# A change to a kernel

A Trainium2 kernel in Tile. Each change is traced through the code before it is run; then its result is given, and at the end why.

## The inputs

From the reference program:

~~~python
D_MODEL = 1024
BATCH = 1
SEQ = 1024
DEPTH = 1
FOX_HEADS = 8
FOX_DIM = 64
FOX_W = FOX_HEADS * FOX_DIM
DSA_HEADS = 8
DSA_DIM = 64
DSA_W = DSA_HEADS * DSA_DIM
IDX_HEADS = 8
IDX_DIM = 64
TOPK_MAX = 256
D_FF = 2816
QB = 128
ALPHA = (2.0 * DEPTH) ** 0.25
BETA = (8.0 * DEPTH) ** -0.25
LN_EPS = 1e-5
NEG_INF = -1e30
IDX_SCALE = (IDX_HEADS ** -0.5) * (IDX_DIM ** -0.5)
IN_WIDTHS = (FOX_W, FOX_W, FOX_W, FOX_HEADS,
             DSA_W, DSA_W, DSA_W, IDX_HEADS * IDX_DIM, IDX_DIM, IDX_HEADS,
             D_MODEL, D_MODEL)
IN_SCALES = (1.0, 1.0, BETA, 1.0,
             1.0, 1.0, BETA, 1.0, 1.0, 1.0,
             1.0, 1.0)
N_IN = sum(IN_WIDTHS)
kernel_name = "fox_dsa_gated_hybrid_deepnorm"
_drawn_inputs = setup_inputs
def setup_inputs(seed: int = 0) -> dict:
    key = jax.random.key(seed)
    keys = jax.random.split(key, 32)
    f32 = jnp.float32
    def nrm(k, shape, fan_in, scale=1.0):
        return jax.random.normal(k, shape, f32) * (scale * fan_in ** -0.5)
    x = jax.random.normal(keys[0], (BATCH, SEQ, D_MODEL), f32)
    in_keys = jax.random.split(keys[1], len(IN_WIDTHS))
    w_in = jnp.concatenate(
        [nrm(kk, (DEPTH, D_MODEL, w), D_MODEL, s)
         for kk, w, s in zip(in_keys, IN_WIDTHS, IN_SCALES)], axis=-1)
    b_forget = jax.random.uniform(keys[2], (DEPTH, FOX_HEADS), f32, 1.0, 6.0)
    w_branch_a = nrm(keys[3], (DEPTH, FOX_W, D_MODEL), FOX_W)
    w_branch_b = nrm(keys[4], (DEPTH, DSA_W, D_MODEL), DSA_W)
    w_out = nrm(keys[5], (DEPTH, D_MODEL, D_MODEL), D_MODEL, BETA)
    ln1_g = 1.0 + 0.02 * jax.random.normal(keys[6], (DEPTH, D_MODEL), f32)
    ln1_b = 0.02 * jax.random.normal(keys[7], (DEPTH, D_MODEL), f32)
    w_ffn_in = nrm(keys[8], (DEPTH, D_MODEL, 2 * D_FF), D_MODEL, BETA)
    w_ffn_out = nrm(keys[9], (DEPTH, D_FF, D_MODEL), D_FF, BETA)
    ln2_g = 1.0 + 0.02 * jax.random.normal(keys[10], (DEPTH, D_MODEL), f32)
    ln2_b = 0.02 * jax.random.normal(keys[11], (DEPTH, D_MODEL), f32)
    return {"x": x, "w_in": w_in, "b_forget": b_forget,
            "w_branch_a": w_branch_a, "w_branch_b": w_branch_b, "w_out": w_out,
            "ln1_g": ln1_g, "ln1_b": ln1_b,
            "w_ffn_in": w_ffn_in, "w_ffn_out": w_ffn_out,
            "ln2_g": ln2_g, "ln2_b": ln2_b}
def setup_inputs(seed=0):
    import zlib
    import numpy as np
    out = dict(_drawn_inputs(seed))
    spreads = {}
    factors = {'ln1_g': 2.732, 'ln1_b': 2.854, 'ln2_g': 2.926, 'ln2_b': 2.83}
    for name, (base, spread) in spreads.items():
        noise = np.random.default_rng([zlib.crc32(name.encode()), seed]).standard_normal(out[name].shape)
        drawn = base * np.exp(spread * noise) if base else spread * noise
        out[name] = __import__('jax').numpy.asarray(drawn.astype(out[name].dtype))
    for name, factor in factors.items():
        out[name] = (out[name] * factor).astype(out[name].dtype)
    return out
~~~

## The kernel

This version passes the check below.

~~~python
from contextlib import ExitStack
from itertools import chain
import concourse.bass as bass
import concourse.tile as tile
from concourse import mybir
from concourse._compat import with_exitstack
F32 = mybir.dt.float32
F32R = mybir.dt.float32r
BF = mybir.dt.bfloat16
I32 = mybir.dt.int32
AF = mybir.ActivationFunctionType
OP = mybir.AluOpType
AX = mybir.AxisListType
PS = bass.MemoryType.PSUM
DR = bass.MemoryType.DRAM
L = 1024
D = 1024
KT = 8
H = 8
NB = 8
FC = 22
ALPHA = 2.0 ** 0.25
LN_EPS = 1e-5
NEG = -1e30
SENT = -3e38
BIG = 2.0 ** 100
TOPK = 256
IDXT = 7
LAG = 2
W = (1, 1, 1, 1)
PW = 512
BIS = ((7, 6, 5),)
IDX_SCALE = (8 ** -0.5) * (64 ** -0.5)
NMM, NT = 2, 2
AHEAD, LASTC = 4, 6
NG = (1, 1, 2, 2, 2, 2, 2, 4)
ORDER = (3, 0, 2, 1)
PHB, PLB = 3, 3
A1 = (1, 2, 2, 2)
VD, LEAD, KSEL = 4, 5, 31
C_FQ, C_FK, C_FV, C_DQ, C_DK, C_DV, C_IQ, C_GA, C_GB, C_MISC = 0, 4, 8, 12, 16, 20, 24, 28, 36, 44
@with_exitstack
def trunk_kernel(ctx: ExitStack, tc: tile.TileContext, xT, xn, wt, wbr, wout, wfi, wfo,
                 lnp, bf, alq, alk, out):
    nc = tc.nc
    te, dve, act, pool, sp = nc.tensor, nc.vector, nc.scalar, nc.gpsimd, nc.sync
    def open_pool(name, bufs=1, **kw):
        s = ExitStack()
        p = s.enter_context(tc.tile_pool(name=name, bufs=bufs, reuse_waits="tile", **kw))
        return p, s
    cst, _c = open_pool("cst")
    ctx.enter_context(_c)
    dram, _d = open_pool("dram", space=DR)
    ctx.enter_context(_d)
    wp, _w = open_pool("wp")
    ctx.enter_context(_w)
    xm, _x = open_pool("xm")
    def f(ap):
        return ap.bitcast(F32)
    jp = wp.tile([128, 128], I32, name="jp", tag="wraw", bufs=2)
    pool.iota(jp, pattern=[[1, 128]], base=0, channel_multiplier=-1)
    identf = cst.tile([128, 128], F32, name="identf")
    dve.tensor_scalar(identf, jp, 0.0, None, op0=OP.is_equal)
    identb = cst.tile([128, 128], BF, name="identb")
    dve.tensor_copy(identb, identf)
    cmask = cst.tile([128, 128], BF, name="cmask")
    dve.tensor_scalar(cmask, jp, 0.0, NEG, op0=OP.is_gt, op1=OP.mult)
    sgn = cst.tile([128, 6, 8], F32, name="sgn")
    wab = cst.tile([128, 6, 8], F32, name="wab")
    epsb = cst.tile([128, 1], F32, name="epsb")
    dve.memset(epsb, LN_EPS)
    def load_w(src, hi=None, lo=None):
        raw = wp.tile([128, 1024], F32, name="wraw", tag="wraw", bufs=2)
        sp.dma_start(raw, src)
        if hi is None:
            hi = wp.tile([128, 1024], F32R, name="whi", tag="whi", bufs=2)
            lo = wp.tile([128, 1024], F32R, name="wlo", tag="wlo", bufs=2)
        act.activation(hi, raw, AF.Copy)
        pool.tensor_tensor(lo, raw, f(hi), op=OP.subtract)
        return hi, lo
    def mm3(ps, terms, first=True, last=True):
        n = len(terms)
        for i, (ah, al, bh, bl) in enumerate(terms):
            te.matmul(ps, ah, bh, start=(first and i == 0), stop=False)
            te.matmul(ps, al, bh, start=False, stop=False)
            te.matmul(ps, ah, bl, start=False, stop=(last and i == n - 1))
    XH = [xm.tile([128, KT, 512], F32R, name=f"xh{h}", tag="x", bufs=4) for h in range(2)]
    XL = [xm.tile([128, KT, 512], F32R, name=f"xl{h}", tag="x", bufs=4) for h in range(2)]
    def proj_half(ps, w, half, m=128, c0=0, n=512):
        hi, lo = w
        mm3(ps, [(hi[:, k * 128:k * 128 + m], lo[:, k * 128:k * 128 + m],
                  XH[half][:, k, c0:c0 + n], XL[half][:, k, c0:c0 + n]) for k in range(KT)])
    psA, _psA = open_pool("psA", space=PS)
    def ps_mm():
        return psA.tile([128, 512], F32, name="mm", tag="mm", bufs=NMM)
    def ps_s(nch):
        return psA.tile([128, nch, 512], F32, name="S", tag=f"S{nch}", bufs=1)
    odr = [dram.tile([4, 128, L], F32, name=f"odr{b}") for b in range(2)]
    gdr = [dram.tile([8, 128, L], F32, name=f"gdr{b}") for b in range(2)]
    mdr = dram.tile([8, 128, L], F32, name="mdr")
    fbd = dram.tile([H, 8, L], F32, name="fbd")
    ald = dram.tile([H, 2, L], F32, name="ald")
    alkd = dram.tile([2, L], F32, name="alkd")
    ydr = [dram.tile([128, D], F32, name=f"ydr{t}") for t in range(NB)]
    hdr = [dram.tile([2, 128, 512], F32, name=f"hdr{c}") for c in range(FC)]
    mk, _mk = open_pool("mk")
    SM = {i: mk.tile([128, 128 * (i + 1)], F32, name=f"sm{i}") for i in range(2, 8)}
    stk, _stk = open_pool("stk")
    idx, _idx = open_pool("idx")
    def load_raw(src):
        raw = wp.tile([128, 1024], F32, name="wraw", tag="wraw", bufs=2)
        sp.dma_start(raw, src)
        return raw
    def split_w(raw, eng):
        hi = wp.tile([128, 1024], F32R, name="whi", tag="whi", bufs=2)
        lo = wp.tile([128, 1024], F32R, name="wlo", tag="wlo", bufs=2)
        act.activation(hi, raw, AF.Copy)
        eng.tensor_tensor(lo, raw, f(hi), op=OP.subtract)
        return hi, lo
    rawm = load_raw(wt[C_MISC])
    for h in range(2):
        for k in range(KT):
            xr = idx.tile([128, 512], F32, name="xr", tag=("t4", "r")[k % 2], bufs=(4, 3)[k % 2])
            sp.dma_start(xr, xT[k][:, h * 512:h * 512 + 512])
            act.activation(XH[h][:, k, :], xr, AF.Copy)
            dve.tensor_tensor(XL[h][:, k, :], xr, f(XH[h][:, k, :]), op=OP.subtract)
            if h == 0 and k == 0:
                whm, wlm = split_w(rawm, dve)
        if h == 0:
            raw0 = load_raw(wt[C_IQ])
    ik1 = idx.tile([128, L], F32R, name="ik1")
    ik2 = idx.tile([128, L], F32R, name="ik2")
    iwT = idx.tile([8, L], F32, name="iwT", tag="t4", bufs=4)
    bft = cst.tile([128, 1], F32, name="bft")
    sp.dma_start(bft[32:40], bf)
    z = idx.tile([128, L], F32, name="z", tag="t4", bufs=4)
    for h in range(2):
        s = slice(h * 512, h * 512 + 512)
        ps = ps_mm()
        proj_half(ps, (whm, wlm), h)
        act.activation(ik1[64:128, s], ps[64:128], AF.Copy)
        dve.tensor_tensor(ik2[64:128, s], ps[64:128], f(ik1[64:128, s]), op=OP.subtract)
        act.activation(iwT[0:8, s], ps[0:8], AF.Copy, scale=IDX_SCALE)
        dve.tensor_scalar(z[32:40, s], ps[32:40], bft[32:40], None, op0=OP.add)
    sp.dma_start(f(ik1[0:64]), f(ik1[64:128]))
    sp.dma_start(f(ik2[0:64]), f(ik2[64:128]))
    pw = psA.tile([128, 6, 8], F32, name="pw", tag="T", bufs=NT)
    for b in range(6):
        te.transpose(pw[:, b, :], iwT[0:8, (b + 2) * 128:(b + 3) * 128], identf[0:8, 0:8])
    act.activation(wab, pw, AF.Abs)
    act.activation(sgn, pw, AF.Sign)
    R = slice(32, 40)
    def t4(name):
        return idx.tile([128, L], F32, name=name, tag="t4", bufs=4)
    e = t4("e")
    act.activation(e[R], z[R], AF.Abs)
    act.activation(e[R], e[R], AF.Exp, scale=-1.0)
    u = t4("u")
    dve.tensor_scalar(u[R], e[R], 1.0, None, op0=OP.add)
    ln = t4("ln")
    act.activation(ln[R], u[R], AF.Ln)
    dve.scalar_tensor_tensor(e[R], u[R], 1.0, e[R], op0=OP.subtract, op1=OP.subtract)
    act.activation(u[R], ln[R], AF.Exp, scale=-1.0)
    dve.tensor_tensor(e[R], e[R], u[R], op=OP.mult)
    dve.tensor_tensor(ln[R], ln[R], e[R], op=OP.subtract)
    dve.scalar_tensor_tensor(z[R], z[R], 0.0, ln[R], op0=OP.min, op1=OP.subtract)
    one = idx.tile([128, 128], F32, name="one")
    dve.memset(one, 1.0)
    cs = e
    for b in range(NB):
        s = slice(b * 128, b * 128 + 128)
        dve.tensor_tensor_scan(cs[R, s], one[R], z[R, s], 0.0, op0=OP.mult, op1=OP.add)
    tot = cst.tile([128, NB], F32, name="tot")
    off = cst.tile([128, NB], F32, name="off")
    dve.tensor_copy(tot[R], cs[R].rearrange("p (b t) -> p b t", b=NB)[:, :, 127])
    dve.tensor_tensor_scan(off[R], one[R, :NB], tot[R], 0.0, op0=OP.mult, op1=OP.add)
    dve.tensor_tensor(off[R], off[R], tot[R], op=OP.subtract)
    dve.tensor_tensor(cs[R].rearrange("p (b t) -> p b t", b=NB),
                      cs[R].rearrange("p (b t) -> p b t", b=NB),
                      off[R][:, :, None].to_broadcast([8, NB, 128]), op=OP.add)
    rr = [idx.tile([128, L], F32R, name=f"rr{i}", tag="t4", bufs=4) for i in range(2)]
    act.activation(rr[0][R], cs[R], AF.Copy)
    dve.tensor_tensor(rr[1][R], cs[R], f(rr[0][R]), op=OP.subtract)
    sp.dma_start(fbd[:, 0, :], f(rr[0][R]))
    sp.dma_start(fbd[:, 1, :], f(rr[1][R]))
    r2 = [idx.tile([128, L], F32R, name=f"r2{i}", tag="t4", bufs=4) for i in range(2)]
    for i in range(2):
        act.activation(r2[i][R], f(rr[i][R]), AF.Copy, scale=-1.0)
        sp.dma_start(fbd[:, 6 + i, :], f(r2[i][R]))
    on = idx.tile([128, L], F32R, name="on", tag="t4", bufs=4)
    act.activation(on[R], cs[R], AF.Copy, scale=0.0, bias=1.0)
    for r in (2, 3, 4, 5):
        sp.dma_start(fbd[:, r, :], f(on[R]))
    ar = idx.tile([128, L], F32, name="ar", tag="t4", bufs=4)
    sp.dma_start(ar[0:16], alq)
    sp.dma_start(ar[32:34], alk)
    arr = idx.tile([128, L], F32R, name="arr", tag="t4", bufs=4)
    act.activation(arr[0:16], ar[0:16], AF.Copy)
    act.activation(arr[32:34], ar[32:34], AF.Copy)
    sp.dma_start(ald.rearrange("h r t -> (h r) t"), f(arr[0:16]))
    sp.dma_start(alkd, f(arr[32:34]))
    for c in range(4):
        w = split_w(raw0, pool) if c == 0 else load_w(wt[C_IQ + c])
        iq = [idx.tile([128, 768], F32R, name="iq", tag="iq", bufs=4) for _ in range(2)]
        for q, (half, c0, n, d0) in enumerate(((0, 256, 256, 0), (1, 0, 512, 256))):
            ps = ps_mm()
            proj_half(ps[:, :n], w, half, c0=c0, n=n)
            for a in range(2):
                src = ps[a * 64:a * 64 + 64, :n]
                t = iq[a][:, d0:d0 + n]
                act.activation(t[0:64], src, AF.Copy)
                dve.tensor_tensor(t[64:128], src, f(t[0:64]), op=OP.subtract)
        for a in range(2):
            h = 2 * c + a
            for i in range(2, 8):
                n = 128 * (i + 1)
                nch = 1 if n <= 512 else 2
                m = n // nch
                if nch == 1 and i == 2:
                    S = [psA.tile([128, 512], F32, name="S", tag="O", bufs=1)]
                elif i == IDXT:
                    S = [psA.tile([128, 512], F32, name="S", tag="T", bufs=NT) for _ in range(2)]
                else:
                    S = [ps_s(nch)]
                lq = iq[a][:, (i - 2) * 128:(i - 1) * 128]
                r = idx.tile([128, L], F32, name="r", tag="r", bufs=3)
                rv = r[:, :n].rearrange("p (a b) -> p a b", a=nch)
                for x in range(nch):
                    o = S[x][:, :m] if len(S) == nch == 2 else (S[0][:, x, :m] if nch == 2 or i == 3 else S[0][:, :m])
                    te.matmul(o, lq, ik1[:, x * m:x * m + m], start=True, stop=False)
                    te.matmul(o, lq, ik2[:, x * m:x * m + m], start=False, stop=True)
                    if len(S) == nch:
                        act.activation(rv[:, x], o, AF.Relu, scale=wab[:, i - 2, h:h + 1])
                if len(S) < nch:
                    act.activation(rv, S[0][:, :, :m], AF.Relu, scale=wab[:, i - 2, h:h + 1])
                if h == 0:
                    dve.tensor_scalar(SM[i], r[:, :n], sgn[:, i - 2, h:h + 1], None, op0=OP.mult)
                else:
                    dve.scalar_tensor_tensor(SM[i], r[:, :n], sgn[:, i - 2, h:h + 1], SM[i],
                                             op0=OP.mult, op1=OP.add)
    for i in range(2, 8):
        dg = SM[i][:, i * 128:]
        pool.affine_select(dg, dg, pattern=[[-1, 128]], base=0, channel_multiplier=1,
                           compare_op=OP.is_ge, fill=NEG)
    _idx.close()
    def select_by_max(i):
        for _ in range(TOPK // 8):
            m8 = mk.tile([128, 8], F32, name="m8", tag="m8", bufs=2)
            dve.max(m8, SM[i])
            dve.match_replace(SM[i], m8, SM[i], SENT)
        dve.tensor_scalar(SM[i], SM[i], SENT, -BIG, op0=OP.not_equal, op1=OP.mult)
    def select_by_bisection(blocks, tag):
        nb = len(blocks)
        def st(n, dt=I32):
            return mk.tile([128, nb], dt, name=f"{n}{tag}")
        u, mp, nt, a, u1, v1, t = (st(n) for n in ("u", "mp", "nt", "a", "u1", "v1", "t"))
        s, thr, k = (st(n, F32) for n in ("s", "thr", "k"))
        for x, i in enumerate(blocks):
            dve.memset(thr[:, x:x + 1], float(2 * TOPK - 1 - 128 * (i + 1)))
        def count(bias):
            for x, i in enumerate(blocks):
                j = at.tile([128, L], BF, name="junk", tag="junk", bufs=1)
                act.activation(j[:, :128 * (i + 1)], SM[i], AF.Sign, bias=bias(x), accum_out=s[:, x:x + 1])
            dve.tensor_tensor(a, s, thr, op=OP.is_ge)
        count(lambda x: 0.0)
        dve.tensor_scalar(u, a, 31, None, op0=OP.logical_shift_left)
        dve.tensor_scalar(mp, a, 1, None, op0=OP.subtract)
        dve.tensor_scalar(mp, mp, 0x7FFFFFFF, None, op0=OP.bitwise_and)
        for b in range(30, -1, -1):
            dve.scalar_tensor_tensor(nt, u, 1 << b, mp, op0=OP.bitwise_or, op1=OP.bitwise_xor)
            count(lambda x: f(nt)[:, x:x + 1])
            dve.scalar_tensor_tensor(u, a, b, u, op0=OP.logical_shift_left, op1=OP.bitwise_or)
        dve.tensor_scalar(u1, u, 0xFFFF, None, op0=OP.bitwise_and)
        dve.tensor_scalar(u1, u1, 1, None, op0=OP.add)
        dve.tensor_scalar(t, u, 16, None, op0=OP.logical_shift_right)
        dve.tensor_scalar(v1, u1, 16, None, op0=OP.logical_shift_right)
        dve.tensor_tensor(t, t, v1, op=OP.add)
        dve.tensor_scalar(u1, u1, 0xFFFF, None, op0=OP.bitwise_and)
        dve.scalar_tensor_tensor(u1, t, 16, u1, op0=OP.logical_shift_left, op1=OP.bitwise_or)
        dve.tensor_scalar(mp, mp, -0x80000000, None, op0=OP.bitwise_xor)
        dve.tensor_tensor(v1, u1, mp, op=OP.bitwise_xor)
        for x, i in enumerate(blocks):
            j = at.tile([128, L], BF, name="junk", tag="junk", bufs=1)
            dve.tensor_scalar(j[:, :128 * (i + 1)], SM[i], f(v1)[:, x:x + 1], 0.0, op0=OP.is_ge, op1=OP.add,
                              accum_out=s[:, x:x + 1])
        dve.tensor_scalar(a, s, float(TOPK), None, op0=OP.is_ge)
        dve.tensor_scalar(a, a, 31, 31, op0=OP.logical_shift_left, op1=OP.arith_shift_right)
        dve.tensor_tensor(v1, u, u1, op=OP.bitwise_xor)
        dve.tensor_tensor(v1, v1, a, op=OP.bitwise_and)
        dve.tensor_tensor(v1, v1, u, op=OP.bitwise_xor)
        dve.tensor_tensor(v1, v1, mp, op=OP.bitwise_xor)
        dve.tensor_scalar(t, v1, 0x7FFFFFFF, None, op0=OP.bitwise_and)
        dve.tensor_scalar(k, f(t), 2.0 ** -126, None, op0=OP.is_ge)
        dve.tensor_tensor(k, k, f(v1), op=OP.mult)
        for x, i in enumerate(blocks):
            S, ki, ci = SM[i], k[:, x:x + 1], s[:, x:x + 1]
            j = at.tile([128, L], BF, name="junk", tag="junk", bufs=1)
            dve.tensor_scalar(j[:, :128 * (i + 1)], S, ki, 0.0, op0=OP.is_gt, op1=OP.add, accum_out=ci)
            dve.tensor_scalar(ci, ci, -1.0, float(TOPK), op0=OP.mult, op1=OP.add)
            for c in range(0, 128 * (i + 1), 512):
                m = min(512, 128 * (i + 1) - c)
                Sc = S[:, c:c + m]
                e = at.tile([128, 512], BF, name="e", tag="e")[:, :m]
                cum = at.tile([128, 512], F32, name="cum", tag="cum")[:, :m]
                dve.tensor_scalar(e, Sc, ki, None, op0=OP.is_equal)
                dve.tensor_tensor_scan(cum, e, e, 0.0, op0=OP.add, op1=OP.max)
                dve.scalar_tensor_tensor(e, cum, ci, e, op0=OP.is_le, op1=OP.mult)
                if c + m < 128 * (i + 1):
                    dve.tensor_tensor(ci, ci, cum[:, m - 1:m], op=OP.subtract)
                dve.scalar_tensor_tensor(Sc, Sc, ki, e, op0=OP.is_gt, op1=OP.add)
                dve.tensor_scalar(Sc, Sc, BIG, BIG, op0=OP.mult, op1=OP.subtract)
    at, _at = open_pool("at")
    def proj_steps(ps, w, half):
        hi, lo = w
        for k in range(KT):
            mm3(ps, [(hi[:, k * 128:k * 128 + 128], lo[:, k * 128:k * 128 + 128],
                      XH[half][:, k], XL[half][:, k])], k == 0, k == KT - 1)
            yield
    def gate(br, c):
        w = load_w(wt[(C_GA, C_GB)[br] + c])
        for h in range(2):
            ps = ps_mm()
            yield from proj_steps(ps, w, h)
            g = at.tile([128, 512], F32, name="g", tag="g", bufs=2)
            act.activation(g, ps, AF.Tanh, scale=0.5)
            sp.dma_start(gdr[br][c, :, h * 512:h * 512 + 512], g)
    def project(br, pr, made):
        qc, kc, vc = ((C_FQ, C_FK, C_FV), (C_DQ, C_DK, C_DV))[br]
        T = [[stk.tile([128, L], F32R, name=nm, tag=nm, bufs=3) for nm in ("Q1", "K1", "Q2", "K2")]
             for _ in range(2)]
        w = load_w(wt[qc + pr])
        for h in range(2):
            s = slice(h * 512, h * 512 + 512)
            ps = ps_mm()
            yield from proj_steps(ps, w, h)
            for a in range(2):
                Q1 = T[a][0]
                src = ps[a * 64:a * 64 + 64]
                act.activation(Q1[0:64, s], src, AF.Copy, scale=0.125)
                dve.scalar_tensor_tensor(Q1[64:128, s], src, 0.125, f(Q1[0:64, s]),
                                         op0=OP.mult, op1=OP.subtract)
        w = load_w(wt[kc + pr])
        for h in range(2):
            s = slice(h * 512, h * 512 + 512)
            ps = ps_mm()
            yield from proj_steps(ps, w, h)
            for a in range(2):
                K1, K2 = T[a][1], T[a][3]
                src = ps[a * 64:a * 64 + 64]
                act.activation(K1[0:64, s], src, AF.Copy)
                dve.tensor_tensor(K2[0:64, s], src, f(K1[0:64, s]), op=OP.subtract)
        for a in range(2):
            hd = 2 * pr + a
            Q1, K1, Q2, K2 = T[a]
            sp.dma_start(f(Q2[0:64]), f(Q1[0:64]))
            sp.dma_start(f(K1[64:128]), f(K1[0:64]))
            if br == 0:
                sp.dma_start(f(Q2[64:68]), fbd[hd, 0:4])
                sp.dma_start(f(K2[64:68]), fbd[hd, 4:8])
            else:
                sp.dma_start(f(Q2[64:66]), ald[hd])
                sp.dma_start(f(K2[64:66]), alkd)
        V = [at.tile([128, NB, 128], F32R, name="V", tag="V", bufs=3) for _ in range(2)]
        made += [t + [v] for t, v in zip(T, V)]
        w = load_w(wt[vc + pr])
        vT = []
        def turn_v(h):
            tv = ps_mm().rearrange("p (t c) -> p t c", t=4)
            for t in range(4):
                te.transpose(tv[:, t, :], vT[h][:, t * 128:t * 128 + 128], identf)
            for a in range(2):
                src = tv[:, :, a * 64:a * 64 + 64]
                hv = V[a][:, h * 4:h * 4 + 4, 0:64]
                act.activation(hv, src, AF.Copy)
                dve.tensor_tensor(V[a][:, h * 4:h * 4 + 4, 64:128], src, f(hv), op=OP.subtract)
        for h in range(2):
            ps = ps_mm()
            for k, _ in enumerate(proj_steps(ps, w, h)):
                if h and k == VD:
                    turn_v(0)
                yield
            vT.append(at.tile([128, 512], F32, name="vT", tag="g", bufs=2))
            act.activation(vT[h], ps, AF.Copy)
        late.append(lambda: turn_v(1))
    def weigh(br, G, P, Q1, K1, Q2, K2):
        nb = 4 if br == 0 else 2
        if True:
            for i in (2 * G, 2 * G + 1):
                n = 128 * (i + 1)
                nn = max(n, 256)
                nch = 1 if n <= 512 else 2
                m = nn // nch
                S = ps_s(nch)
                qs = slice(i * 128, i * 128 + 128)
                diag = br == 0 or i < 2
                d0 = i * 128 - (nch - 1) * m
                for x in range(nch):
                    ks = slice(x * m, x * m + m)
                    te.matmul(S[:, x, :m], Q1[:, qs], K1[:, ks], start=True, stop=False)
                    if diag and x == nch - 1:
                        te.matmul(S[:, x, d0:d0 + 128], identb, cmask, start=False, stop=False)
                    te.matmul(S[:, x, :m], Q2[:64 + nb, qs], K2[:64 + nb, ks], start=False, stop=True)
                m = n // nch
                Sv = S[:, :nch, :m]
                p = at.tile([128, L], F32, name="p", tag="p", bufs=4)[:, :n]
                pv = p.rearrange("p (a b) -> p a b", a=nch)
                st = at.tile([128, 4], F32, name="st", tag="st", bufs=6)
                if diag:
                    dve.tensor_reduce(st[:, 1:2], Sv, axis=AX.XY, op=OP.max, negate=True)
                    act.activation(pv, Sv, AF.Exp, bias=st[:, 1:2], accum_out=st[:, 2:3])
                else:
                    dve.tensor_tensor_reduce(pv, Sv, SM[i].rearrange("p (a b) -> p a b", a=nch), 1.0, SENT,
                                             op0=OP.add, op1=OP.max, accum_out=st[:, 0:1])
                    dve.tensor_scalar(st[:, 1:2], st[:, 0:1], -1.0, None, op0=OP.mult)
                    act.activation(p, p, AF.Exp, bias=st[:, 1:2], accum_out=st[:, 2:3])
                dve.reciprocal(st[:, 3:4], st[:, 2:3])
                for c in range(0, n, PW):
                    pc = p[:, c:min(n, c + PW)]
                    pool.tensor_scalar(pc, pc, st[:, 3:4], 1.0, op0=OP.mult, op1=OP.mult)
                P.append(p)
                yield
    def average(br, hd, G, P, V):
        if True:
            O = psA.tile([128, 256], F32, name="O", tag="O", bufs=1)
            def turn(y):
                T = psA.tile([128, 512], F32, name="T", tag="T", bufs=NT)
                ph = at.tile([128, 512], F32R, name="ph", tag="ph", bufs=PHB)
                pl = at.tile([128, 512], F32R, name="pl", tag="pl", bufs=PLB)
                last = y == G
                blocks = [(1, 0, 0), (2, 0, 1), (3, 1, 1)] if last else \
                    [(0, 0, 0), (1, 0, 1), (2, 1, 0), (3, 1, 1)]
                if last:
                    blocks = [(2, 0, 0), (3, 0, 1), (1, 1, 1)]
                    c = 128
                    pool.memset(f(ph[:, 0:128]), 0.0)
                    pool.memset(f(pl[:, 0:128]), 0.0)
                else:
                    c = 0
                for s, jj, qq in blocks:
                    j = 2 * y + jj
                    te.transpose(T[:, s * 128:s * 128 + 128], P[qq][:, j * 128:j * 128 + 128], identf)
                act.activation(ph[:, c:], T[:, c:], AF.Copy)
                dve.tensor_tensor(pl[:, c:], T[:, c:], f(ph[:, c:]), op=OP.subtract)
                return last, ph, pl
            def gather(y, last, ph, pl):
                for jj in range(2):
                    j = 2 * y + jj
                    r0 = ((1 - jj) if last else jj) * 256
                    te.matmul(O, V[:, j, :], ph[:, r0:r0 + 256], start=(j == 0), stop=False)
                    te.matmul(O, V[:, j, :], pl[:, r0:r0 + 256], start=False, stop=(last and jj == 1))
            ready = []
            for y in range(G + 1):
                ready.append(turn(y))
                yield
                if len(ready) > LAG:
                    gather(y - LAG, *ready.pop(0))
                    if y < G or ready:
                        yield
            while ready:
                gather(G + 1 - len(ready), *ready.pop(0))
                if ready:
                    yield
            o = at.tile([64, 256], F32, name="o", tag="o", bufs=3)
            act.activation(o, O[64:128], AF.Copy)
            dve.tensor_tensor(o, O[0:64], o, op=OP.add)
            r0 = (hd % 2) * 64
            sp.dma_start(odr[br][hd // 2, r0:r0 + 64, G * 256:G * 256 + 256], o)
            yield
    def branch(br, oh, ol, emit):
        for k in range(4):
            raw = bp.tile([128, L], F32, name="oraw", tag="oraw", bufs=2)
            sp.dma_start(raw, odr[br][k])
            act.activation(oh[k], raw, AF.Copy)
            dve.tensor_tensor(ol[k], raw, f(oh[k]), op=OP.subtract)
        for c in range(8):
            if c % 2 == 0:
                wh, wl = load_w(wbr[br, c // 2])
            b0 = (c % 2) * 512
            for h in range(2):
                s = slice(h * 512, h * 512 + 512)
                g = bp.tile([128, 512], F32, name="g", tag="g", bufs=4)
                sp.dma_start(g, gdr[br][c, :, s])
                ps = ps_b()
                mm3(ps, [(wh[:, b0 + k * 128:b0 + k * 128 + 128], wl[:, b0 + k * 128:b0 + k * 128 + 128],
                          oh[k][:, s], ol[k][:, s]) for k in range(4)])
                dve.scalar_tensor_tensor(g, g, 1.0, ps, op0=OP.add, op1=OP.mult)
                emit(c, h, g)
            if c % 2:
                k = br * 4 + c // 2
                load_w(wout[k * 128:k * 128 + 128], WOH[k], WOL[k])
    gates = [gate(br, c) for br in range(2) for c in range(8)]
    units = [[] for _ in range(8)]
    late = []
    def filler():
        count = 0
        for n in range(8):
            for g in [gates.pop(0) for _ in range(NG[n])] + \
                    ([project(*divmod(n + 1, 4), units[n + 1])] if n < 7 else []):
                for _ in g:
                    count += 1
                    if late and count >= VD:
                        late.pop()()
                    yield
                count = 0
        while late:
            late.pop()()
    total = [16 * g + (48 if n < 7 else 0) for n, g in enumerate(NG)]
    done = [0]
    def fill(work, upto):
        while done[0] < upto:
            done[0] += 1
            next(work, None)
    def scores(k, P):
        n, a, G = todo[k]
        return weigh(n // 4, G, P, *units[n][a][:4])
    todo = [(n, a, G) for n in range(8) for a in range(2) for G in ORDER]
    order = tc.manual_schedule(engines={te.engine})
    order.__enter__()
    for _ in project(0, 0, units[0]):
        pass
    work = filler()
    P = []
    for _ in scores(0, P):
        fill(work, done[0] + LEAD)
    lead = done[0]
    for k, (n, a, G) in enumerate(todo):
        Pn = []
        ahead = scores(k + 1, Pn) if k < 63 else iter(())
        back = average(n // 4, 2 * (n % 4) + a, G, P, units[n][a][4])
        nb = 2 * (G + 1)
        slots = [back] * nb
        slots.insert(A1[G], ahead)
        slots.insert(0, ahead)
        if k == KSEL:
            for blocks in BIS:
                select_by_bisection(blocks, blocks[0])
            for i in range(2, 8):
                if not any(i in blocks for blocks in BIS):
                    select_by_max(i)
        at0 = done[0]
        part = sum(W[g] for _, _, g in todo[8 * n:k + 1])
        goal = sum(total[:n]) + total[n] * part // (2 * sum(W)) + lead * (64 - k) // 64
        for x, g in enumerate(slots):
            next(g, None)
            fill(work, at0 + (goal - at0) * (x + 1) // len(slots))
        for g in (ahead, back):
            for _ in g:
                pass
        P = Pn
    for _ in work:
        pass
    order.__exit__(None, None, None)
    _at.close()
    _psA.close()
    psB, _psB = open_pool("psB", space=PS)
    def ps_b():
        return psB.tile([128, 512], F32, name="ob", tag="ob", bufs=6)
    _stk.close()
    _mk.close()
    bp, _bp = open_pool("bp")
    wo, _wo = open_pool("wo", side="right")
    WOH, WOL = [], []
    for k in range(KT):
        WOH.append(wo.tile([128, D], F32R, name=f"woh{k}"))
        WOL.append(wo.tile([128, D], F32R, name=f"wol{k}"))
    OA = [xm.tile([128, 4, L], F32R, name=f"oa{x}", tag="x", bufs=4) for x in range(2)]
    MH, ML = [], []
    for h in range(2):
        MH.append(xm.tile([128, KT, 512], F32R, name=f"mh{h}", tag="x", bufs=4))
        ML.append(xm.tile([128, KT, 512], F32R, name=f"ml{h}", tag="x", bufs=4))
    OB = [[bp.tile([128, L], F32R, name=f"ob{x}{k}") for k in range(4)] for x in range(2)]
    def emit_b(c, h, g):
        m = bp.tile([128, 512], F32, name="m", tag="m", bufs=2)
        sp.dma_start(m, mdr[c, :, h * 512:h * 512 + 512])
        dve.tensor_tensor(g, g, m, op=OP.add)
        act.activation(MH[h][:, c], g, AF.Copy, scale=0.5)
        dve.scalar_tensor_tensor(ML[h][:, c], g, 0.5, f(MH[h][:, c]), op0=OP.mult, op1=OP.subtract)
    branch(0, [OA[0][:, k] for k in range(4)], [OA[1][:, k] for k in range(4)],
           lambda c, h, g: sp.dma_start(mdr[c, :, h * 512:h * 512 + 512], g))
    branch(1, OB[0], OB[1], emit_b)
    _bp.close()
    order = tc.manual_schedule(engines={te.engine})
    order.__enter__()
    fin, _fin = open_pool("fin")
    Y = [fin.tile([128, D], F32, name=f"y{t}") for t in range(NB)]
    for t in range(NB):
        sp.dma_start(Y[t], xn[t * 128:t * 128 + 128])
    def ln_vec(pool_, i):
        v = pool_.tile([128, D], F32, name=f"ln{i}")
        sp.dma_start(v, lnp[i:i + 1].to_broadcast([128, D]))
        return v
    def add_half(y, ns, ps, bs, n):
        dve.scalar_tensor_tensor(y[:, ns], y[:, ns], ALPHA, ps, op0=OP.mult, op1=OP.add)
        dve.bn_stats(bs[:, n, :], y[:, ns])
    def layer_norm(pool_, y, bs, g, b, spread=False):
        mv = pool_.tile([128, 6], F32, name="mv", tag="mv", bufs=2)
        dve.bn_aggr(mv[:, 0:2], bs)
        act.activation(mv[:, 2:3], mv[:, 1:2], AF.Sqrt, bias=epsb)
        dve.reciprocal(mv[:, 3:4], mv[:, 2:3])
        dve.tensor_scalar(mv[:, 4:5], mv[:, 1:2], LN_EPS, mv[:, 3:4], op0=OP.add, op1=OP.mult)
        dve.scalar_tensor_tensor(mv[:, 5:6], mv[:, 4:5], -0.5, mv[:, 3:4], op0=OP.mult, op1=OP.mult)
        dve.scalar_tensor_tensor(mv[:, 4:5], mv[:, 5:6], 1.5, mv[:, 3:4], op0=OP.add, op1=OP.mult)
        for n in range(2):
            ns = slice(n * 512, n * 512 + 512)
            dve.scalar_tensor_tensor(y[:, ns], y[:, ns], mv[:, 0:1], g[:, ns], op0=OP.subtract, op1=OP.mult)
            if spread:
                act.activation(y[:, ns], y[:, ns], AF.Copy, scale=mv[:, 4:5])
                pool.tensor_tensor(y[:, ns], y[:, ns], b[:, ns], op=OP.add)
            else:
                dve.scalar_tensor_tensor(y[:, ns], y[:, ns], mv[:, 4:5], b[:, ns], op0=OP.mult, op1=OP.add)
            yield ns
    def turn_x1(t):
        out = []
        for q in range(2):
            tp = psB.tile([128, 4, 128], F32, name="tp", tag="tp", bufs=2)
            for k in range(4):
                te.transpose(tp[:, k, :], Y[t][:, (q * 4 + k) * 128:(q * 4 + k) * 128 + 128], identf)
            out.append(tp)
        return out
    x0h = xm.tile([128, KT, 512], F32R, name="x0h", tag="x", bufs=4)
    x0l = xm.tile([128, KT, 512], F32R, name="x0l", tag="x", bufs=4)
    x1h = xm.tile([128, KT, 512], F32R, name="x1h", tag="x", bufs=4)
    x1l = xm.tile([128, KT, 512], F32R, name="x1l", tag="x", bufs=4)
    B11, B21 = ((x0h[:, q * 4:q * 4 + 4], x0l[:, q * 4:q * 4 + 4]) for q in range(2))
    B22, T1 = ((x1h[:, q * 4:q * 4 + 4], x1l[:, q * 4:q * 4 + 4]) for q in range(2))
    def first_half(t):
        s = slice(t * 128, t * 128 + 128)
        for tp, (h, l) in zip(turn_x1(t), (B11, B21)):
            act.activation(h[:, :, s], tp, AF.Copy)
            dve.tensor_tensor(l[:, :, s], tp, f(h[:, :, s]), op=OP.subtract)
    g1, b1 = ln_vec(fin, 0), ln_vec(fin, 1)
    for t in range(NB):
        half, c0 = divmod(t * 128, 512)
        bs = fin.tile([128, 2, 6], F32, name="bs", tag="bs", bufs=2)
        for n in range(2):
            ns = slice(n * 512, n * 512 + 512)
            ps = ps_b()
            mm3(ps, [(MH[half][:, k, c0:c0 + 128], ML[half][:, k, c0:c0 + 128],
                      WOH[k][:, ns], WOL[k][:, ns]) for k in range(KT)])
            add_half(Y[t], ns, ps, bs, n)
        for _ in layer_norm(fin, Y[t], bs, g1, b1):
            pass
        sp.dma_start(ydr[t], Y[t])
        if t >= 4:
            first_half(t - 4)
    _wo.close()
    ffr, _ffr = open_pool("ffr", side="right")
    T2, T3, T4 = ([ffr.tile([128, 4, 512], F32R, name=f"{n}{x}") for x in "hl"] for n in ("t2", "t3", "t4"))
    def second_half(t):
        s = slice(t * 128, t * 128 + 128)
        (b11h, b11l), (b21h, b21l), (b22h, b22l), (t1h, t1l), (t2h, t2l), (t3h, t3l), (t4h, t4l) = \
            ((h[:, :, s], l[:, :, s]) for h, l in (B11, B21, B22, T1, T2, T3, T4))
        b12, b22 = turn_x1(4 + t)
        ra, rb = (fin.tile([128, 2, 4, 128], F32, name=n, tag=n) for n in (f"y{t % 2 * 2}", f"y{t % 2 * 2 + 1}"))
        r1, r2, r3, r4 = ra[:, 0], ra[:, 1], rb[:, 0], rb[:, 1]
        dve.tensor_tensor(r1, b12, f(b11h), op=OP.subtract)
        act.activation(b22h, b22, AF.Copy)
        dve.tensor_tensor(r1, r1, f(b11l), op=OP.subtract)
        dve.tensor_tensor(r2, b22, r1, op=OP.subtract)
        dve.tensor_tensor(b22l, b22, f(b22h), op=OP.subtract)
        dve.tensor_tensor(r3, r2, f(b11h), op=OP.subtract)
        pool.tensor_tensor(r4, f(b21h), r2, op=OP.subtract)
        act.activation(t1h, r1, AF.Copy)
        act.activation(t2h, r2, AF.Copy)
        dve.tensor_tensor(r3, r3, f(b11l), op=OP.subtract)
        pool.tensor_tensor(r4, r4, f(b21l), op=OP.add)
        dve.tensor_tensor(t1l, r1, f(t1h), op=OP.subtract)
        act.activation(t3h, r3, AF.Copy)
        dve.tensor_tensor(t2l, r2, f(t2h), op=OP.subtract)
        act.activation(t4h, r4, AF.Copy)
        pool.tensor_tensor(t3l, r3, f(t3h), op=OP.subtract)
        pool.tensor_tensor(t4l, r4, f(t4h), op=OP.subtract)
    ring = [(wp, "whi", 2), (wp, "wlo", 2), (wp, "whi", 2), (wp, "wlo", 2)] + [(ffr, "ws", 3)] * 3
    def slot():
        at_ = ring.pop(0)
        ring.append(at_)
        return at_[0].tile([128, 2, 512], F32R, name="w", tag=at_[1], bufs=at_[2])
    def split(s, raw):
        act.activation(s[:, 0], raw, AF.Copy)
        pool.tensor_tensor(s[:, 1], raw, f(s[:, 0]), op=OP.subtract)
    def product(ps, w, x, first=True, last=True):
        mm3(ps, [(w[:, 0, k * 128:k * 128 + 128], w[:, 1, k * 128:k * 128 + 128], x[0][:, k], x[1][:, k])
                 for k in range(4)], first, last)
    def c11(bank, w, between=None):
        ps = bank()
        product(ps, w[0], B11)
        u = ffr.tile([128, 2, 512], F32, name="u", tag="u", bufs=AHEAD)
        act.activation(u[:, 0], ps, AF.Copy)
        if between:
            between()
        ps = bank()
        product(ps, w[1], B21)
        dve.tensor_tensor(u[:, 1], ps, u[:, 0], op=OP.add)
        act.activation(u[:, 1], u[:, 1], AF.Silu)
        return u
    ahead = []
    turns = [lambda t=t: second_half(t) for t in range(4)]
    turns.pop(0)()
    for c in range(AHEAD):
        raw = load_raw(wfi[c])
        w = [slot(), slot()]
        split(w[0], raw[:, 0:512])
        split(w[1], raw[:, 512:1024])
        ahead.append(c11(ps_b, w, turns.pop(0) if c % 2 == 0 else None))
        if c % 2 and turns:
            turns.pop(0)()
    for turn in turns:
        turn()
    _fin.close()
    _psB.close()
    psC, _psC = open_pool("psC", space=PS)
    def ps_c():
        return psC.tile([128, 512], F32, name="pb", tag="pb", bufs=8)
    ffl, _ffl = open_pool("ffl")
    ring[0:0] = [(ffl, "wt", 4)] * 4
    for c in range(FC):
        g = load_raw(wfi[c])
        up = ffl.tile([128, 1024], F32, name="wup", tag="wup", bufs=2)
        sp.dma_start(up, wfi[FC + c])
        g1_, g2_, u1_, u2_ = g[:, 0:512], g[:, 512:1024], up[:, 0:512], up[:, 512:1024]
        new = c >= len(ahead)
        a11, a12 = (slot(), slot()) if new else (None, None)
        s2, s3, s1, s4, a22 = (slot() for _ in range(5))
        r1, r2, r3, r4 = (ffl.tile([128, 512], F32, name="ss", tag="ss", bufs=4) for _ in range(4))
        dve.tensor_tensor(r1, u1_, u2_, op=OP.add)
        dve.tensor_tensor(r2, r1, g1_, op=OP.subtract)
        dve.tensor_tensor(r3, g1_, u1_, op=OP.subtract)
        dve.tensor_tensor(r4, g2_, r2, op=OP.subtract)
        if new:
            split(a11, g1_)
            split(a12, g2_)
        split(s2, r2)
        split(s3, r3)
        split(s1, r1)
        split(s4, r4)
        split(a22, u2_)
        u = c11(ps_c, (a11, a12)) if new else ahead[c]
        h = ffl.tile([128, 2, 512], F32, name="h", tag="h", bufs=2)
        U, sg, h0, h1 = u[:, 0], u[:, 1], h[:, 0], h[:, 1]
        def add(to, w, x, *more):
            ps = ps_c()
            product(ps, w, x)
            for o, i in ((to, to), *more) if to is not None else more:
                dve.tensor_tensor(o, ps, i, op=OP.add)
        add(U, s2, T2)
        add(None, s3, T3, (h0, U))
        add(None, s1, T1, (h1, h0), (U, U))
        add(U, s4, B22)
        act.activation(U, U, AF.Silu)
        add(h0, a22, T4)
        dve.tensor_tensor(h1, h1, U, op=OP.mult)
        dve.tensor_tensor(h0, h0, sg, op=OP.mult)
        sp.dma_start(hdr[c].rearrange("a p t -> p a t"), h)
    _ffl.close()
    _x.close()
    _ffr.close()
    _psC.close()
    fo, _fo = open_pool("fo")
    fe, _fe = open_pool("fe")
    fy, _fy = open_pool("fy", side="right")
    fring = [(fe, 3)] * 3 + [(fo, 5)] * 5
    psD, _psD = open_pool("psD", space=PS)
    V2 = []
    def down(half):
        acc = [[psD.tile([128, 512], F32, name="acc", tag="acc", bufs=8) for _ in range(2)] for _ in range(4)]
        tiles = []
        for c in range(FC):
            home, bufs = fring.pop(0)
            fring.append((home, bufs))
            oh, ol = (home.tile([128, D], F32R, name=n, tag=n, bufs=bufs) for n in ("foh", "fol"))
            load_w(wfo[c * 128:c * 128 + 128], oh, ol)
            hr = fe.tile([128, 512], F32, name="hr", tag="hr", bufs=3)
            sp.dma_start(hr, hdr[c][half])
            hh, hl = (home.tile([128, 512], F32R, name=n, tag=n, bufs=bufs) for n in ("hh", "hl"))
            act.activation(hh, hr, AF.Copy)
            dve.tensor_tensor(hl, hr, f(hh), op=OP.subtract)
            tiles.append((hh, hl, oh, ol))
            if c < FC - LASTC:
                for t in range(4):
                    step(acc, t, tiles[c:], c)
        if not V2:
            V2.extend((ln_vec(fy, 2), ln_vec(fy, 3)))
        for t in range(4):
            y = fy.tile([128, D], F32, name="y", tag="y", bufs=3)
            tt = half * 4 + t
            sp.dma_start(y, ydr[tt])
            bs = fy.tile([128, 2, 6], F32, name="bs", tag="bs", bufs=2)
            for n in range(2):
                step(acc, t, tiles[FC - LASTC:], FC - LASTC, (n,))
                add_half(y, slice(n * 512, n * 512 + 512), acc[t][n], bs, n)
            for ns in layer_norm(fy, y, bs, *V2, tt < 6):
                sp.dma_start(out[tt * 128:tt * 128 + 128, ns], y[:, ns])
    def step(acc, t, tiles, c, halves=(0, 1)):
        s = slice(t * 128, t * 128 + 128)
        for n in halves:
            ns = slice(n * 512, n * 512 + 512)
            mm3(acc[t][n], [(hh[:, s], hl[:, s], oh[:, ns], ol[:, ns]) for hh, hl, oh, ol in tiles],
                c == 0, c + len(tiles) == FC)
    down(0)
    down(1)
    order.__exit__(None, None, None)
    _psD.close()
    _fe.close()
    _fo.close()
    _fy.close()
def _layout(i):
    import numpy as np
    def chunks(w):
        k, n = w.shape
        return w.reshape(k // 128, 128, n // 128, 128).transpose(2, 1, 0, 3)
    x = np.asarray(i["x"])[0]
    w = np.asarray(i["w_in"])[0]
    misc = np.zeros((1024, 128), w.dtype)
    misc[:, 0:8] = w[:, 3656:3664]
    misc[:, 32:40] = w[:, 1536:1544]
    misc[:, 64:128] = w[:, 3592:3656]
    tr = np.concatenate([w[:, 0:1536], w[:, 1544:3080], w[:, 3080:3592], w[:, 3664:5712], misc], axis=1)
    wt = chunks(tr).reshape(-1, 128, 1024)
    wbr = np.stack([chunks(np.asarray(i[n])[0]) for n in ("w_branch_a", "w_branch_b")])
    wbr = wbr.reshape(2, 4, 2, 128, 512).transpose(0, 1, 3, 2, 4).reshape(2, 4, 128, 1024)
    wfi = chunks(np.asarray(i["w_ffn_in"])[0]).reshape(-1, 128, 1024)
    lnp = np.stack([np.asarray(i[n])[0] for n in ("ln1_g", "ln1_b", "ln2_g", "ln2_b")])
    t = np.arange(1024, dtype=np.float32)
    alq = np.zeros((16, 1024), np.float32)
    for h in range(8):
        alq[2 * h] = -(2.0 ** -(h + 1)) * t
        alq[2 * h + 1] = 2.0 ** -(h + 1)
    alk = np.stack([np.ones(1024, np.float32), t])
    return {"xT": x.T, "xn": x, "wt": wt, "wbr": wbr, "wout": np.asarray(i["w_out"])[0],
            "wfi": wfi, "wfo": np.asarray(i["w_ffn_out"])[0], "lnp": lnp,
            "bf": np.asarray(i["b_forget"]).reshape(8, 1), "alq": alq, "alk": alk}
def kernel(**inputs):
    import numpy as _np
    import concourse.bacc as _bacc
    import concourse.tile as _tile
    from concourse import mybir as _mybir
    from concourse.bass_utils import run_bass_kernel_spmd as _run
    nc = _bacc.Bacc("TRN2", target_bir_lowering=False, num_devices=1)
    arrays, args = {}, {}
    for name, a in _layout(inputs).items():
        a = _np.ascontiguousarray(a)
        arrays[f"in_{name}_dram"] = a
        args[name] = nc.dram_tensor(f"in_{name}_dram", a.shape, _mybir.dt.from_np(a.dtype),
                                    kind="ExternalInput").ap()
    args["xT"] = args["xT"].rearrange("(k p) t -> k p t", p=128)
    o = nc.dram_tensor("out_0_dram", (1024, 1024), _mybir.dt.float32, kind="ExternalOutput").ap()
    with _tile.TileContext(nc) as tc:
        trunk_kernel(tc, **args, out=o)
    r = _run(nc, [arrays], core_ids=[0])
    return r.results[0]["out_0_dram"].reshape(1, 1024, 1024)
~~~

## The check

Each version is built for the chip and then run in the instruction-level simulator with its race detector on. The run must end, and the outputs must be finite and agree with the reference within bounds. A version can fail by a data race, a semaphore race, a deadlock, NaN or inf, wrong values, a read of memory that it has not written, or a refusal by the build. The simulator fills memory that was never written with NaN and refuses most reads of bytes that still belong to an earlier tile. Tile gives a tile its slot at its first write; tiles of one tag take their slots in the order in which the code first writes them, while other ready work may be reordered; a deadlock over slots is found when the kernel is built.

## Change 1, to the kernel above

~~~diff
--- before.py
+++ after.py
@@ -33,7 +33,7 @@
 IDX_SCALE = (8 ** -0.5) * (64 ** -0.5)
 NMM, NT = 2, 2
 AHEAD, LASTC = 4, 6
-NG = (1, 1, 2, 2, 2, 2, 2, 4)
+NG = (3, 2, 2, 2, 2, 2, 2, 1)
 ORDER = (3, 0, 2, 1)
 PHB, PLB = 3, 3
 A1 = (1, 2, 2, 2)
~~~

### Trace

1. The diff has one hunk. `NG` goes from (1,1,2,2,2,2,2,4) to (3,2,2,2,2,2,2,1). It sets how many `gate` generators `filler` places before each `project`, and it feeds `total`, hence `goal`. It shifts the trace position of writes to `gdr`, Q1/K1/Q2/K2, V and vT, and of PSUM tag `mm`. No shape, tag or bufs changes.

2. Are all gates still consumed? 3+2+2+2+2+2+2+1 = 16 and `gates` holds 2×8 = 16, so `gates.pop(0)` never runs dry and every `gdr[br][c]` is written. Closed.

3. Step counts: a gate yields 2×8 = 16 and a project yields 16+16+16 = 48. `total` becomes 96, then 80 six times, then 16 for n = 7, where no project is left. It was 64 for n = 7 before. `lead`: `scores(0, P)` has G = 3, `weigh` yields twice, and `fill(work, done[0] + LEAD)` runs 5 each time, so `lead` = 10.

4. Are the Q/K lists present when `scores(k + 1, Pn)` indexes `units[n][a]` at k = 8n+7? `made +=` runs on the 33rd step of a project, at prefix + 16g + 33. Done at that point is prefix + total·7//8 plus a share of the lead. For n = 0: 84 + 9 = 93 against 81. For g = 2: at least 70 against 65. `goal = sum(total[:n]) + total[n] * part // (2 * sum(W))` closes it.

5. Do the three slots of Q1..K2 or V now block TensorE's fixed order? Unit n+1's second tile reuses unit n's a = 0 slot, whose last score reader is issued at k = 8n+2. With g = 2, Q starts after 32 of 80 steps, and with g = 3 after 48 of 96, a later fraction than 16 of 64 before. For n = 1, the first K matmul that needs a PSUM slot freed by Q is step 49 of 80, around k = 8n+4, after those scores. V is turned later still. No cycle appears.

6. Is each V fully written before it is read? The second half comes through `late.append(lambda: turn_v(1))`, which runs at `if late and count >= VD`, with VD = 4. A project's tail runs on step prefix(n)+1, where `count` restarts in the next gate, so `turn_v(1)` is traced at step prefix(n)+4. It writes `V[a][:, 4:8, ...]`.

7. Reader: `average` with G = 3 comes first (`ORDER` begins with 3). Its back calls are turn 0, turn 1, turn 2, gather 0, turn 3, gather 1, gather 2, gather 3. `slots` after the inserts is ahead, back, back, ahead, then six backs: 10 entries. Gather 2, the first to use `V[:, j, :]` with j = 4, 5, is slot x = 8.

8. Middle trip, n = 6, k = 48: at0 = prefix + 10·17//64 = prefix+2. Goal = prefix + 80//8 + 10·16//64 = prefix+12. Before x = 8, done = prefix + 2 + 10·8//10 = prefix+10, past 4. V is complete.
   First such trip, k = 0: done is already 10 before the loop, past 4. Fine too.

9. Last unit, n = 7, k = 56: at0 comes from k = 55, prefix + 10·9//64 = prefix+1. Goal = prefix + 16·1//8 + 10·8//64 = prefix + 2 + 1 = prefix+3. Before slot 8, done = prefix + 1 + 2·8//10 = prefix+2; before slot 9 it is also prefix+2 (2·9//10 = 1). Even the end of k = 56 reaches only prefix+3. Step prefix+4 falls in k = 57, whose goal is prefix + 4 + 1 = prefix+5.
   With the old `total[7]` = 64, the goal was prefix+9 and done before slot 8 was prefix+7.

10. So gathers 2 and 3 of k = 56 issue `te.matmul(O, V[:, j, :], ...)` for j = 4..7 before any write of those columns in that tile. `turn_v(0)` has written only columns 0..3, giving the tile its slot. The slot comes from tag `V`, bufs = 3, held earlier by another unit's V. Dependencies are recorded in trace order, so no semaphore makes the reads wait for a write that comes later in the code; the later write would wait for the reads instead.

11. Remaining places: the selection at k = 31 and the `SM` reads that follow it do not depend on `NG`. vT and `g` share a tag with two slots; the n = 7 gate writes its first `g` after step 8, beyond the late turn. Nothing else is found.

12. Weighing: the fault at k = 56 is set by trace order and so is certain on every schedule. The matmul reads bytes of the last unit's V that this tile never wrote. The simulator is expected to stop there, before wrong values could reach the output.

Verdict before the run: it reads memory that it has not written, or goes out of bounds (chance of passing: 3 in 100).

### Result

The version read memory that it had not written, or went out of bounds.

~~~text
RuntimeError: Attempt to read data for sbuf tensor V_7692 (id: 1136) accessed memory that's potentially conflicting with
  - V_5984 (line 363, id: 909)
~~~

## Trying a fix

Steps 9 and 10 found this fault. V_7692 is then likely the last unit's first V, read by the gather for j = 4, 5 at k = 56, and V_5984 the slot's earlier owner. The message names neither a unit nor the reading line. The late turn must be traced sooner when n = 7.

~~~diff
--- before.py
+++ after.py
@@ -499,5 +499,5 @@
                 for _ in g:
                     count += 1
-                    if late and count >= VD:
+                    if late and count >= (VD if n < 7 else 1):
                         late.pop()()
                     yield
~~~

For n = 7 the late turn now runs at prefix+1, which is reached by the end of k = 55, before any back slot of k = 56. It still follows the gate's first matmuls, so the order of first writes under tags mm and g is unchanged. Other units keep VD, and their turns come in time. NG stays as changed. What remains is a fault hidden behind the stopped run; the slot counts show none. Chance of passing: 92 in 100.

The patched version passed the check.

The run confirms that the patched version passes the simulator's check; it was not run on a chip. The patch cures the fault: the write of the last unit's second half now comes before its reader in program order. It gives up three of the four filler steps between that unit's last projection matmuls and its transposes. No unit has a guard: those before the last still rely on `VD` and the step count, and the last relies on the step count reaching prefix+1 before slot 8 of k = 56.

## Why change 1 failed

The rule comes from the code and from step 10, and the message fits it: outside a `tile_critical` section, the program order in which the code issues a write and a read of the same bytes of one tile decides which bytes the read gets. Nothing in `average` makes the pending `turn_v(1)` run first. Before the change these lines were protected only by the step counts: the larger `NG[7]` gave a `goal` that carried `filler` past the write before slot 8.

A chip would be harmed, by the code (not run): the matmuls would multiply an earlier head's V values, and the proper write comes later.

The trace in hindsight. Steps 9 and 10 decided it. Recounted and holding: 16 gates, `lead` 10, `made` at 81 against 93, ten slots with the seventh `back` at x = 8, prefix+10 at k = 48, prefix+5 as the goal of k = 57. Step 5's worry about slots is settled to this extent: the version was built and reached the simulator, so no deadlock stopped the build. The trace named no second fault, and the patched version's run showed none.

To carry over. When a change redistributes the filler work that carries a deferred write, recount for each unit, the last above all, the step that issues the write against the step count reached before its first reader.
